# A change to a kernel

A Trainium2 kernel in raw Bass. Each change is traced through the code before it is run; then its result is given, and at the end why.

## The inputs

From the reference program:

~~~python
D_MODEL = 1024
BATCH = 1
SEQ = 1024
DEPTH = 1
DEC_BATCH = 8
DEC_SEQ = 1
PAST_LEN = 2048
PAGE_SIZE = 128
A_HEADS = 8
A_KV_HEADS = 2
A_HEAD_DIM = 64
A_GROUP = A_HEADS // A_KV_HEADS
WINDOW = 128
N_BUCKETS = 32
MAX_DISTANCE = 128
A_Q_COLS = A_HEADS * A_HEAD_DIM
A_KV_COLS = A_KV_HEADS * A_HEAD_DIM
POOL_WINDOWS = (2, 4, 8, 16)
POOL_GROUPS = 4
POOL_GROUP_W = 128
POOL_W = POOL_GROUPS * POOL_GROUP_W
POOL_BUF = 15
C_HEADS = 4
C_HEAD_DIM = 128
C_W = C_HEADS * C_HEAD_DIM
C_CHUNK = 128
N_BRANCH = 3
IN_COLS = A_Q_COLS + 2 * A_KV_COLS + POOL_W + 4 * C_W + 2 * C_HEADS + N_BRANCH * D_MODEL
PEER_HEADS = 8
PEER_DK = 256
N_KEYS = 128
N_EXPERTS = N_KEYS * N_KEYS
PEER_TOPK = 16
PEER_BLOCK = 256
EPS = 1e-6
kernel_name = "hybrid_swa_pool_mlstm_peer_step"
~~~

The reference program's inputs, by name, type and shape:

~~~text
x_prompt: float32 [1, 1024, 1024]
x_sample: float32 [8, 1, 1024]
cache_k: float32 [1, 8, 128, 2, 64]
cache_v: float32 [1, 8, 128, 2, 64]
state_pool: float32 [1, 8, 15, 512]
state_mlstm_c: float32 [1, 8, 4, 128, 128]
state_mlstm_n: float32 [1, 8, 4, 128]
state_mlstm_m: float32 [1, 8, 4]
rel_bias: float32 [32, 8]
norm1_g: float32 [1, 1024]
w_in: float32 [1, 1024, 6408]
q_norm_g: float32 [1, 64]
k_norm_g: float32 [1, 64]
attn_sink: float32 [1, 8]
w_pool: float32 [1, 4, 128, 128]
pool_scale: float32 [1, 512]
b_igate: float32 [1, 4]
b_fgate: float32 [1, 4]
h_norm_g: float32 [1, 128]
w_br_a: float32 [1, 512, 1024]
w_br_b: float32 [1, 512, 1024]
w_br_c: float32 [1, 512, 1024]
w_out: float32 [1, 1024, 1024]
norm2_g: float32 [1, 1024]
peer_wq: float32 [1, 1024, 2048]
peer_k1: float32 [1, 128, 128]
peer_k2: float32 [1, 128, 128]
peer_u: float32 [1, 16384, 1024]
peer_v: float32 [1, 16384, 1024]
~~~

## The kernel

This version passes the check below. Parts that the changes do not touch are left out, as marked.

~~~python
import math
from contextlib import ExitStack
import numpy as np
import concourse.bass as bass
from concourse import mybir
F32, U32, BF16 = mybir.dt.float32, mybir.dt.uint32, mybir.dt.bfloat16
ALU, ACT, AX = mybir.AluOpType, mybir.ActivationFunctionType, mybir.AxisListType
P = 128
D = 1024
KC = D // P
SEQ, NS = 1024, 8
TILES = SEQ // P
NT = 2
TOK = NT * P
PASSES = TILES // NT
# ... lines 16 to 21 left out
CH, CD = 4, 128
CD1 = CD + 1
PH, PK = 8, 16
# ... lines 25 to 27 left out
LOWEST = -3e38
QK0, V0, G0, PIN0, CQ0, CK0, CO0, CV0 = 0, 640, 768, 776, 1288, 1800, 2312, 2824
# ... lines 30 to 44 stand in the diff
    branch = [(("b", t, i), w * 44 / 48) for t in range(NT) for i, w in enumerate(BRANCH)]
    merge = [(("m", k, i), 72 / 48) for k in range(3 * KC) for i in range(2)]
    output = [(("o", i), 12 / 8) for i in range(NO)]
# ... lines 48 to 56 left out
    done = 0
    for p, points, upto in stretches:
        goal = sum(w for _, w in points)
        at, count = float(done), upto - done
        for key, w in points:
            at += w * count / goal
            last = min(2 * round(at / 2), upto)
            plan[p][key] = (done, last)
# ... lines 65 to 72 stand in the diff
PLAN = share_out()
ON_VECTOR = {"z": (3,), "b": (1, 5), "m": (1, 4, 6), "o": (1, 3, 5), "f": (2,)}
def vector_slots():
    own = set()
    for of_pass in PLAN:
        for key, (first, last) in of_pass.items():
            for n in range(first, last):
# ... lines 80 to 82 left out
ON_DVE = vector_slots()
PE_UPTO = [0]
# ... lines 85 to 107 left out
    def at(self, name, rounds=0):
        return self.n * rounds + self.order.index(name) + 1
# ... lines 110 to 115 left out
SMP = {"p": Steps("c_tr", "b_xtr", "b_tr", "a_bmm", "a_qtr", "a_ktr", "b_mm", "c_bc", "a_smm", "a_str", "c_hmm",
    "a_ptr", "a_pv", "sample_s", "xb_mm"),
       "a": Steps("m_sig", "c_T", "b_T", "a_kT", "c_e", "c_ln", "c_x", "a_s", "a_es", "a_p", "c_hr", "a_ya", "t_sel",
    "t_xb"),
       "v": Steps("q_sq_ready", "q_ss_ready", "q_ms40", "q_qk_scaled", "b_s1", "b_p", "c_m0", "c_abs", "c_lf0", "c_qk", "c_qk1", "c_nq", "c_nq1", "c_lf", "c_i", "c_mt",
    "c_d", "c_S", "c_den0", "c_den1", "c_denabs", "c_den2", "c_rd", "c_dg", "c_nn1", "c_nn2", "a_qT", "a_b",
# ... lines 122 to 128 left out
def build(nc, x_prompt, x_sample, cache_k, cache_v, state_pool, st_c, st_n, st_m, rel, relr, consts, rows, cols,
# ... lines 130 to 138 left out
    with ctx:
# ... lines 140 to 143 left out
        got = [s[f"got{r}"] for r in range(RING)]
        free = [s[f"free{r}"] for r in range(RING)]
        w_in = [s["w_in0"], s["w_in1"]]
        ps = ctx.enter_context(nc.psum_tensor("ps", [P, 8, 512], F32))
# ... lines 148 to 156 left out
        gates2 = sb("gates", [P, 2, NT, P])
        eidx2 = sb("eidx", [P, 2, NT, P], U32)
        dots = sb("dots", [P, RING])
        gel = sb("gel", [P, RING])
        wgt = sb("wgt", [P, RING])
        dgs = sb("dgs", [P, RING, P])
        xx = sb("xx", [P, 2 * D])
        xcur, xres = xx[:, 0:D], xx[:, D:2 * D]
# ... lines 165 to 169 left out
        xin = sb("xin", [P, NT, D])
        xT = sb("xT", [P, KC, TOK + NS])
        yT = sb("yT", [P, 12, TOK + NS])
        arena = sb("arena", [P, NT * ZW + 2048 + RING * 2 * D])
        R = sb("R", [P, 4 * D])
        wbuf = sb("wbuf", [P, 2, KC * ZC])
# ... lines 176 to 185 left out
        ring = arena[:, NT * ZW + 2048:NT * ZW + 2048 + RING * 2 * D].rearrange("p (r n) -> p r n", r=RING)
# ... lines 187 to 189 left out
        mT = R[:, 0:KC * (TOK + NS)].rearrange("p (c n) -> p c n", c=KC)
# ... lines 191 to 215 left out
        xin_s = extra[0:NS, 0:D]
# ... lines 217 to 235 left out
        selT, sel = extra[0:64, D + 128:D + 136], extra[0:NS, D + 136:D + 200]
# ... lines 237 to 252 left out
        def columns(p):
            return slice(0, NT * P + (NS if p == LAST else 0))
        def x_of(t):
            return xin[:, t, :] if t < NT else xin_s
        def xs_of(t):
            return xs[:, t, :] if t < NT else grow[0:NS, :]
# ... lines 259 to 268 stand in the diff
            def load_c(r):
# ... lines 270 to 277 left out
            sp.wait_ge(s["ycT_done"], TILES)
# ... lines 279 to 286 left out
            sp.dma_start(selT, selmat[:, 0:NS]).then_inc(s["c_load"], 16)
# ... lines 288 to 292 left out
            sp.wait_ge(s["v_shift"], TILES + 1)
# ... lines 294 to 320 left out
        def sample_tensor(pe, point):
            mm, tr = nc.tensor.matmul, nc.tensor.transpose
# ... lines 323 to 422 left out
        def sample_vector(dve, point):
            v = nc.vector
            n = PASSES + 1
            scale = float(CD) ** -0.5
# ... lines 427 to 545 left out
            dve.wait_ge(s["smp_a"], SMP["a"].at("a_es"))
            dve.wait_ge(s["smp_a"], SMP["a"].at("a_p"))
# ... lines 548 to 558 left out
            dve.wait_ge(s["smp_a"], SMP["a"].at("c_hr"))
            v.tensor_tensor(hh, hh, hr_s, ALU.mult).then_inc(s["smp_v"], SMP["v"].step("c_hy"))
            dve.wait_ge(s["smp_v"], SMP["v"].at("c_hy"))
            dve.wait_ge(s["smp_a"], SMP["a"].at("m_sig"))
# ... lines 563 to 566 left out
        def sample_experts_tensor(pe, point):
            mm = nc.tensor.matmul
            pe.wait_ge(s["q_evac"], 2 * PH * PASSES + 2)
            for k in range(2):
                last = mm(ps[0:64, 2 + k, 0:NKEY], qTsmp[:, k, :], keys[:, k, :], start=True, stop=True)
            last.then_inc(s["smp_p"], SMP["p"].step("sample_s"))
            for q in range(2):
                last = mm(ps[0:64, 6 + q, :], sel, grow[0:NS, q * 512:(q + 1) * 512], start=True, stop=True)
# ... lines 575 to 589 stand in the diff
            act.wait_ge(s["eidx_ready"], PH * LAST + 1)
            f(ssb[0:64, :, 0, :], ps[0:64, 2:4, 0:NKEY], ACT.Copy).then_inc(s["smp_a"], SMP["a"].step("t_sel"))
            act.wait_ge(s["smp_p"], SMP["p"].at("xb_mm"))
            act.wait_ge(s["scr_out"], 32 * PASSES)
            f(xin[0:64, 0, :].rearrange("p (q n) -> p q n", q=2), ps[0:64, 6:8, :], ACT.Copy).then_inc(s["smp_a"], SMP["a"].step("t_xb"))
# ... lines 595 to 602 left out
            act.wait_ge(s["esub"], PH * PASSES + 1)
            act.wait_ge(s["erec"], PH * PASSES)
# ... lines 605 to 616 stand in the diff
                search(LAST, h, lambda i: point(LAST, "e", 4 * (h - SOON[LAST]) + i))
            after = 4 * (PH - SOON[LAST])
            dve.wait_ge(s["smp_a"], SMP["a"].at("t_sel"))
            dve.wait_ge(s["eidx_ready"], PH * PASSES)
# ... lines 621 to 627 left out
            dve.wait_ge(s["smp_v"], SMP["v"].at("t_erec"))
# ... lines 629 to 660 stand in the diff
                return bass.AP(tensor=t.tensor, offset=off, ap=ap)
# ... lines 662 to 669 left out
            def gain(which, n):
                if n:
                    sp.wait_ge(s["xs_ready"], norms((n - 1) // 2, (n - 1) % 2, len(tiles_of((n - 1) // 2))))
                sp.dma_start(grow[:, :], at(gains, which * D, [[0, P], [1, D]])).then_inc(s["g_in"], 16)
            used = [None]
            def weights(src, shape, count, sem, base, per, between=(), free_after=None):
                width = int(np.prod(shape))
                def load(i, k):
                    sp.dma_start(wbuf[:, k, 0:width], src[i]).then_inc(w_in[k], 16)
                for k in range(2):
                    if used[0]:
                        sp.wait_ge(used[0][0], used[0][1 + k])
                    if k and free_after:
                        sp.wait_ge(*free_after)
                    load(k, k)
                for step in between:
                    step()
                for i in range(2, count):
                    sp.wait_ge(sem, base + per * (i - 1))
                    load(i, i % 2)
                used[0] = (sem, base + per * (count - 1), base + per * count)
            def tiles_from(a, p):
                return a[NT * p:NT * (p + 1)].rearrange("t p d -> p t d")
            def load_x(p):
                if p:
                    sp.wait_ge(s["scr_out"], 32 * p)
                sp.dma_start(xin[:, :, :], tiles_from(x_prompt, p)).then_inc(s["x_in"], 16)
                if p == LAST:
                    sp.dma_start(xin_s, x_sample).then_inc(s["xs_in"], 16)
                gain(0, 2 * p)
            def load_bias(p):
                if p == 0:
                    sp.wait_ge(s["buck_sb"], 1)
                    table = T[0:AH, 1024:1408]
                    sp.dma_start(bass.AP(tensor=biasfull.tensor, offset=0, ap=[[2 * P, AH], [AH * 2 * P, P], [1, 2 * P]]),
                                 bass.AP(tensor=table.tensor, offset=table.offset + P - 1, ap=[table.ap[0], [-1, P], [1, 2 * P]])
                                 ).then_inc(s["scratch_w"], 16)
                    sp.wait_ge(s["scratch_w"], 16)
                sp.wait_ge(s["xs_ready"], norms(p, 0, len(tiles_of(p))))
                sp.dma_start(bias, biasfull).then_inc(s["bias_in"], 16)
            def reload_x(p):
                sp.wait_ge(s["tile_v"], tile.at("L0_ready", NT * (p + 1)))
                if p == LAST:
                    sp.wait_ge(s["smp_v"], SMP["v"].at("c_y"))
                    sp.wait_ge(s["smp_a"], SMP["a"].at("a_ya"))
# ... lines 715 to 721 stand in the diff
                sp.wait_ge(s["qkn"], PASSES)
# ... lines 723 to 728 left out
                sp.dma_start(m_p, mprev[0:1, :]).then_inc(s["outs"], 16)
# ... lines 730 to 742 stand in the diff
                sp.dma_start(tiles_from(x2_scr, p), xin[:, :, :]).then_inc(s["scr_out"], 16)
                weights(w_q, (KC, P), 2 * PH, s["kq_mm"], 2 * PH * p, 1, [lambda: load_x(p + 1)] if p < LAST else [])
            sp.wait_ge(s["sample_y"], 1)
            sp.dma_start(y_s, xin_s).then_inc(s["y_out"], 16)
# ... lines 747 to 749 left out
            sp.wait_ge(s["y_out"], 16 * (TILES + 1))
        @block.tensor
        def _(pe):
            mm = nc.tensor.matmul
# ... lines 754 to 757 left out
            mm(ps[0:AH, 0, 0:384], T[0:33, 512:520], T[0:33, 0:384], start=True, stop=True).then_inc(s["buck_mm"], 1)
            pe.wait_ge(s["buck_sb"], 1)
            added = [0]
            def add_slots(last):
                for n in range(added[0], last):
# ... lines 763 to 774 stand in the diff
                if key in PLAN[p]:
                    add_slots(PLAN[p][key][0])
            def norm(p, which):
                for i, (t, rows_) in enumerate(tiles_of(p)):
# ... lines 779 to 785 left out
                pe.wait_ge(s["xT_ready"], norms(p, which, len(tiles_of(p))))
# ... lines 787 to 804 stand in the diff
                    here, before = NT * p + t + 2, NT * p + t + 1
# ... lines 806 to 826 left out
                    mm(ps[:, 7, 0:CH], tri, lf[:, CH * t:CH * t + CH], start=True, stop=True).then_inc(s["cs_mm"], 1)
# ... lines 828 to 830 left out
                    mm(ps[:, 6, :], ones[:, :], tmpi[:, 0:512], start=True, stop=True).then_inc(s["arow_mm"], 1)
# ... lines 832 to 901 left out
                done = NT * (p + 1)
# ... lines 903 to 906 left out
                pe.wait_ge(s["CT_ready"], done + 1)
# ... lines 908 to 915 left out
                pe.wait_ge(s["ycT_done"], done)
                if p == LAST:
                    pe.wait_ge(s["state_out_sb"], 1)
            def merge(p):
                m = columns(p)
                for k in range(3 * KC):
                    b = k % 3
                    n = p * UNITS + NZ + k
                    pe.wait_ge(w_in[k % 2], 16 * (n // 2 + 1))
                    pe.wait_ge(s["gated"], 3 * KC * p + k + 1)
                    wv = wbuf[:, k % 2, 0:12 * P].rearrange("p (c n) -> p c n", c=12)
# ... lines 927 to 935 left out
            def output(p):
# ... lines 937 to 954 stand in the diff
                    for k in range(2):
                        n = p * UNITS + NZ + 3 * KC + NO + 2 * h + k
                        pe.wait_ge(w_in[k], 16 * (n // 2 + 1))
                        wv = wbuf[:, k, 0:KC * P].rearrange("p (c n) -> p c n", c=KC)
# ... lines 959 to 962 left out
                def similarities(h):
                    for k in range(2):
                        pe.wait_ge(s["q_evac"], 2 * PH * p + 2 + k + 1 + 2 * h)
                        pe.wait_ge(s["s_evac"], 2 * PH * p + k + 1 + 2 * h)
# ... lines 967 to 972 left out
                for h in range(PH):
                    point(p, "f", h, 0)
                    if h + 1 < PH:
                        queries(h + 1)
                    point(p, "f", h, 1)
                    if h + 1 < PH:
                        similarities(h + 1)
                    point(p, "f", h, 2)
                    point(p, "f", h, 3)
            for p in range(PASSES):
                norm(p, 0)
                project(p)
                branches(p)
# ... lines 986 to 989 left out
                norm(p, 1)
# ... lines 991 to 997 stand in the diff
            def load_cur(g):
                act.wait_ge(s["scr_out"], 32 * (g // NT + 1))
                act.dma_start(xcur, xs_scr[g]).then_inc(s["cur_in"], 16)
            def load_res(g):
                act.wait_ge(s["scr_out"], 32 * (g // NT + 1))
                if g:
                    act.wait_ge(s["y_out"], 16 * g)
                act.dma_start(xres, x2_scr[g]).then_inc(s["res_in"], 16)
            def store_tile(g):
                act.wait_ge(s["y_final"], g + 1)
                act.dma_start(y_p[g], xres).then_inc(s["y_out"], 16)
            def point(p, *key):
                for n in range(*PLAN[p].get(key, (0, 0)), 2):
                    g, q, j, u = slot_of(n)
# ... lines 1012 to 1034 stand in the diff
                w = slice(tiles[0][0], tiles[-1][0] + 1)
                if which == 0:
                    act.wait_ge(s["x_in"], 16 * (2 * p + 1))
# ... lines 1038 to 1044 stand in the diff
                last.then_inc(s["ssq"], 1)
                act.wait_ge(s["inv_ready"], 2 * p + which + 1)
                f(rstd[:, w], inv4[:, w], ACT.Sqrt).then_inc(s["rstd_ready"], 1)
                point(p, "n", which)
                for i, (t, rows_) in enumerate(tiles):
                    act.wait_ge(s["xs_tr"], norms(p, which, i + 1))
                    b = 2 + 2 * t
                    f(xT[:, :, t * P:t * P + rows_].rearrange("p (a c) n -> p a c n", a=2),
                      ps[:, b:b + 2, :].rearrange("p a (c n) -> p a c n", c=4)[:, :, :, 0:rows_], ACT.Copy).then_inc(s["xT_ready"], 1)
            def exponents(p, h):
                act.wait_ge(s["esub"], PH * p + h + 1)
                if h or p:
                    act.wait_ge(s["erec"], PH * p + h)
                for i, t in enumerate(range(NT)):
                    e = gates2[:, p % 2, t, PK * h:PK * h + PK]
                    last = f(e, e, ACT.Exp, accum_out=esm[:, i:i + 1])
                last.then_inc(s["eexp"], 1)
            def project(p):
                tiles = tiles_of(p)
# ... lines 1064 to 1079 stand in the diff
                act.wait_ge(s["expf"], p + 1)
                f(lnf, expf, ACT.Ln, bias=1.0).then_inc(s["lnf"], 1)
                act.wait_ge(s["qkn"], p + 1)
                act.wait_ge(s["bias_in"], 16 * (p + 1))
                for t in range(NT):
                    here, before = NT * p + t + 2, NT * p + t + 1
                    act.wait_ge(s["yaT_tr"], before)
                    f(qks, z[:, t, 0:640], ACT.Copy).then_inc(s["qks_ready"], 1)
                    act.wait_ge(s["cq_tr"], before)
                    act.wait_ge(s["pooly_mm"], before)
                    f(pcs, z[:, t, PIN0:PIN0 + 1024], ACT.Copy).then_inc(s["pcs_ready"], 1)
                    act.wait_ge(s["state_mm"], before)
                    f(kcs, z[:, t, CK0:CK0 + 512], ACT.Copy, scale=float(CD) ** -0.5).then_inc(s["kcs_ready"], 1)
# ... lines 1093 to 1095 left out
                    f(qTs, ps[:, 2, :].rearrange("p (j n) -> p j n", j=4), ACT.Copy).then_inc(s["qT_ready"], 1)
                    act.wait_ge(s["pin_tr"], here)
                    act.wait_ge(s["hist_done"], before)
                    f(pinT[:, :, 16:16 + P], ps[:, 6, :].rearrange("p (j n) -> p j n", j=4), ACT.Copy).then_inc(s["pinT_ready"], 1)
                    act.wait_ge(s["ck_tr"], here)
                    act.wait_ge(s["S_mm"], before)
                    f(kcT, ps[:, 5, :], ACT.Copy).then_inc(s["kcT_ready"], 1)
# ... lines 1103 to 1133 left out
            def merge(p):
                m = columns(p)
                for k in range(3 * KC):
                    b = k % 3
                    act.wait_ge(s["gate_mm"], 3 * KC * p + k + 1)
                    act.wait_ge(s["merged"], KC * p + k // 3 + 1)
                    f(sgs[:, b, m], ps[:, 2 + 2 * b, m], ACT.Tanh, scale=0.5).then_inc(s["sig_done"], 1)
# ... lines 1141 to 1145 left out
            def find(p):
                m = slice(0, NT * P)
                def queries(h):
                    for k in range(2):
# ... lines 1150 to 1153 left out
                        f(yT[:, k, m], ps[:, 2 + k, m], ACT.Copy).then_inc(s["q_evac"], 1)
                def similarities(h):
                    if p:
                        act.wait_ge(s["idx1"], PH * p + 1)
                    for k in range(2):
                        act.wait_ge(s["s_mm"], 2 * PH * p + k + 3 + 2 * h)
                        f(sides[h][:, k, :, :], ps[:, 4 + k, m].rearrange("p (t n) -> p t n", n=P), ACT.Copy).then_inc(s["s_evac"], 1)
                queries(0)
                similarities(0)
                for h in range(PH):
                    point(p, "f", h, 0)
                    if h + 1 < PH:
                        queries(h + 1)
                    if SOON[p] < PH and h % 2:
                        exponents(p, h // 2)
                    point(p, "f", h, 1)
                    if h + 1 < PH:
                        similarities(h + 1)
                    point(p, "f", h, 2)
                    if SOON[p] == PH:
                        exponents(p, h)
                    point(p, "f", h, 3)
            for p in range(PASSES):
                norm(p, 0)
                project(p)
                branches(p)
# ... lines 1180 to 1183 left out
                norm(p, 1)
# ... lines 1185 to 1191 stand in the diff
            dve.memset(T[0:33, 512:520], NEG).then_inc(s["init_v"], 1)
# ... lines 1193 to 1203 left out
            unadded, ended = [], [0]
            def add_row(n):
# ... lines 1206 to 1208 left out
                if before:
                    dve.wait_ge(free[before[-1] % RING], before[-1] // RING + 1)
                else:
                    dve.wait_ge(s["res_in"], 16 * (g + 1))
                v.scalar_tensor_tensor(xres, ring[:, j, D:2 * D], wgt[:, j:j + 1], xres, ALU.mult, ALU.add).then_inc(free[j], 1)
# ... lines 1214 to 1220 stand in the diff
                    dve.wait_ge(free[before[-1] % RING], before[-1] // RING + 1)
# ... lines 1222 to 1241 stand in the diff
                w = slice(tiles[0][0], tiles[-1][0] + 1)
                n = 2 * p + which + 1
                dve.wait_ge(s["ssq"], n)
                v.tensor_scalar(ms4[:, w], ssq[:, w], 1.0 / D, EPS, ALU.mult, ALU.add).then_inc(s["ms_ready"], 1)
# ... lines 1246 to 1252 left out
                for t, rows_ in tiles:
                    if t == NT:
                        dve.wait_ge(s["xs_ready"], norms(p, which, t))
                    v.scalar_tensor_tensor(xs_of(t)[0:rows_, :], x_of(t)[0:rows_, :], rstd[0:rows_, t:t + 1], grow[0:rows_, :],
# ... lines 1257 to 1263 stand in the diff
                sq = R[:, 0:NT * 640].rearrange("p (t n) -> p t n", t=NT)[:, :, :]
# ... lines 1265 to 1405 left out
                done = NT * (p + 1)
# ... lines 1407 to 1428 left out
            def merge(p):
# ... lines 1430 to 1433 left out
                for k in range(3 * KC):
# ... lines 1435 to 1444 left out
                    if b == 2:
                        dve.wait_ge(s["prod"], KC * p + k // 3 + 1)
                        v.tensor_tensor(mT[:, k // 3, m], pr[:, m], sgs[:, 2, m], ALU.add).then_inc(s["merged"], 1)
                    point(p, "m", k, 1)
            def output(p):
# ... lines 1450 to 1461 stand in the diff
                ii = i16[0:rows_, 0:2 * tiles * 16].rearrange("p (k t n) -> p k t n", k=2, t=tiles)
# ... lines 1463 to 1547 left out
                v.tensor_copy(experts, eab[0:rows_, 2, 0:m].rearrange("p (t n) -> p t n", t=tiles)).then_inc(s["eidx_ready"], 1)
                if between:
                    between(3)
            def search(p, h, between):
                if p or h:
                    dve.wait_ge(s["eidx_ready"], PH * p + h)
                hold(dve, s["s_evac"], 2 * PH * p + 4 + 2 * h)
                n = PH * p + 1 + h
                count = NT
                e = gates2[:, p % 2, :, PK * h:PK * h + PK]
                topk(n, sides[h], srep, P, count, e, eidx2[:, p % 2, :, PK * h:PK * h + PK], between)
                dve.wait_ge(s["eexp"], n)
                v.reciprocal(esr[:, 0:count], esm[:, 0:count]).then_inc(s["erec"], 1)
                dve.wait_ge(s["erec"], n)
                v.tensor_tensor(e, e, esr[:, 0:count].unsqueeze(2).broadcast_to([P, count, PK]), ALU.mult).then_inc(s["gate_ready"], 1)
            def project(p):
                def at(c):
                    for t in range(NT):
                        point(p, "z", c, t)
                left = range(SOON[p - 1], PH) if p else ()
                for h in left:
                    search(p - 1, h, lambda i: at(4 * (h - SOON[p - 1]) + i))
                for c in range(4 * len(left), NZ):
                    at(c)
            def find(p):
                for h in range(SOON[p]):
                    search(p, h, lambda i: point(p, "f", h, i) if SOON[p] == PH else point(p, "f", 2 * h + i // 2, i % 2))
            for p in range(PASSES):
                norm(p, 0)
                project(p)
                branches(p)
# ... lines 1579 to 1581 left out
                output(p)
# ... lines 1583 to 1590 stand in the diff
                pool.sem_inc(s[n], 1)
# ... lines 1592 to 1633 left out
            def gather(last):
# ... lines 1635 to 1645 stand in the diff
                if p:
                    gather(PLAN[p][key][0] + RING - 2)
            for p in range(PASSES):
                for t in range(NT):
# ... lines 1650 to 1652 left out
                    shift_keys(p, t)
# ... lines 1654 to 1660 stand in the diff
    import concourse.bacc as bacc
# ... lines 1662 to 1688 left out
    w1 = np.asarray(w_in)[0]
    pts = np.cumsum([512, 128, 128, 512, 512, 512, 512, 4, 4, 512, 1024, 1024, 1024])
    aq, ak, av, pin, cq, ck, cv, ci, cf, co, ga, gb, gc = np.split(w1, pts[:-1], axis=1)
    aq = aq.reshape(D, AH, AD)[:, perm].reshape(D, 512)
# ... lines 1693 to 1705 stand in the diff
    sink = np.asarray(attn_sink)[0]
    rows = np.concatenate([np.tile(np.asarray(q_norm_g)[0], AH), np.tile(np.asarray(k_norm_g)[0], AKV), np.asarray(h_norm_g)[0],
                           np.asarray(b_igate)[0], np.asarray(b_fgate)[0], sink])[None]
# ... lines 1709 to 1745 left out
~~~

## The check

Each version is built for the chip and then run in the instruction-level simulator with its race detector on. The run must end, and the outputs must be finite and agree with the reference within bounds. A version can fail by a data race, a semaphore race, a deadlock, NaN or inf, wrong values, a read of memory that it has not written, or a refusal by the build. The simulator fills memory that was never written with NaN and refuses most reads of bytes that still belong to an earlier tile.

## Change 1, to the kernel above

~~~diff
--- before.py
+++ after.py
@@ -30,15 +30,20 @@
 ZC = 210
 NZ = 16
 ZW = ZC * NZ
-OC = 128
-NO = D // OC
+ZP = 2 * ZC
+PAIRS = NZ // 2
+OC = 256
+BLOCKS = D // OC
+NO = 2 * BLOCKS
+HALF = KC // 2
 UNITS = NZ + 3 * KC + NO + 2 * PH
 RING = 8
-SLOTS = TILES * P
+SAMPLES_AT = (TILES - 1) * P
+SLOTS = TILES * P + PK
 def tiles_before(p):
     return NT * p + (p > LAST)
 def share_out():
-    first = [(("f", h, i), w if h else 0) for h in range(PH) for i, w in enumerate(FIND)]
+    first = [(("f", h, i), w if h > 1 else 0) for h in range(PH) for i, w in enumerate(FIND)]
     search = [(("f", h, i), 52 / 16) for h in range(PH) for i in range(2)]
     start, end = [(("n", 0), 4)], [(("n", 1), 4)]
     project = [(("z", c, t), 60 / 32) for c in range(NZ) for t in range(NT)]
@@ -65,8 +70,8 @@
             done = last
         assert done == upto
     return plan
-KEPT = (48, 16, 16, 16)
-SOON = (8, 4, 4, 4)
+KEPT = (40, 16, 16, 16)
+SOON = (4, 4, 4, 4)
 SAMPLE_POINTS, TAIL_POINTS = 11, 48
 FIND = (2, 1, 2, 2)
 BRANCH = (4, 4, 2, 2, 4, 2, 6)
@@ -259,10 +264,21 @@
         def z_of(t):
             return z[:, t, :] if t < NT else zs_early
         def slot_of(n):
-            return n // P, n % P, n % RING, n // RING
+            if n < SAMPLES_AT:
+                g, q = n // P, n % P
+            elif n < SAMPLES_AT + PK:
+                g, q = TILES, n - SAMPLES_AT
+            else:
+                g, q = (n - PK) // P, (n - PK) % P
+            return g, q, n % RING, n // RING
+        def last_of(g):
+            return {TILES: SAMPLES_AT + PK, TILES - 1: SLOTS}.get(g, P * (g + 1)) - 1
         def gate_of(n):
             g, q, _, _ = slot_of(n)
-            return gates2[:, g // NT % 2, g % NT, q:q + 1]
+            return gates2[:, g // NT % 2, g % NT, q:q + 1] if g < TILES else gates2[0:PH * NS, 0, 0, q:q + 1]
+        def gated_after(n):
+            g, q, _, _ = slot_of(n)
+            return PH * (g // NT) + q // PK + 1 if g < TILES else PH * PASSES + 1
         def norms(p, which, i):
             return 2 * tiles_before(p) + which * len(tiles_of(p)) + i
         def sample_loads(sp, at):
@@ -575,15 +591,6 @@
             last.then_inc(s["smp_p"], SMP["p"].step("xb_mm"))
             for i in range(TAIL_POINTS):
                 point(LAST, "e", i)
-        def sample_add_tensor(pe):
-            mm = nc.tensor.matmul
-            pe.wait_ge(s["s_evac"], 2 * PH * PASSES + 2)
-            for j in range(PK):
-                pe.wait_ge(s["diagd"], PE_UPTO[SLOTS] + j + 1)
-                for q in range(2):
-                    last = mm(ps[0:NS, 4 + q, :], dgs[0:64, j % RING, 0:NS], ring[0:64, j % RING, D + q * 512:D + (q + 1) * 512],
-                              start=(j == 0), stop=(j == PK - 1))
-                last.then_inc(free[j % RING], 1)
         def sample_experts_scalar(act, point, exponents):
             f = nc.scalar.activation
             act.wait_ge(s["smp_p"], SMP["p"].at("sample_s"))
@@ -605,12 +612,6 @@
             f(gates2[0:64, 0, 0, 0:PK], gates2[0:64, 0, 0, 0:PK], ACT.Exp).then_inc(s["eexp"], 1)
             for i in range(after + 3, TAIL_POINTS):
                 point(LAST, "e", i)
-        def sample_add_scalar(act):
-            f = nc.scalar.activation
-            for j in range(0, PK, 2):
-                act.wait_ge(s["dotted"], SLOTS + j + 2)
-                k = j % RING
-                f(gel[0:64, k:k + 2], dots[0:64, k:k + 2], ACT.Gelu).then_inc(s["gelud"], 1)
         def sample_experts_vector(dve, topk, point, search):
             v = nc.vector
             for h in range(SOON[LAST], PH):
@@ -629,32 +630,6 @@
             v.tensor_tensor(e, e, esr[0:64, 0:1].unsqueeze(2).broadcast_to([64, 1, PK]), ALU.mult).then_inc(s["gate_ready"], 1)
             for i in range(after + 4, TAIL_POINTS):
                 point(LAST, "e", i)
-        def sample_add_vector(dve):
-            v = nc.vector
-            dve.wait_ge(s["smp_a"], SMP["a"].at("t_xb"))
-            dve.wait_ge(s["gate_ready"], PH * PASSES + 1)
-            for j in range(PK):
-                r, n = j % RING, SLOTS + j
-                dve.wait_ge(got[r], 16 * (n // RING + 1))
-                v.tensor_tensor_reduce(ring[0:64, r, 0:D], ring[0:64, r, 0:D], xin[0:64, 0, :], 1.0, 0.0, ALU.mult, ALU.add,
-                                       dots[0:64, r:r + 1]).then_inc(s["dotted"], 1)
-                if j % 2 == 1:
-                    dve.wait_ge(s["gelud"], n // 2 + 1)
-                    for q in (j - 1, j):
-                        if q >= RING:
-                            dve.wait_ge(free[q % RING], (SLOTS + q) // RING)
-                        v.tensor_scalar(dgs[0:64, q % RING, 0:NS], selT, gel[0:64, q % RING:q % RING + 1], gates2[0:64, 0, 0, q:q + 1],
-                                        ALU.mult, ALU.mult).then_inc(s["diagd"], 1)
-            for r in range(RING):
-                dve.wait_ge(free[r], (SLOTS + PK) // RING)
-            v.tensor_tensor(xin_s.rearrange("p (q n) -> p q n", q=2), xin_s.rearrange("p (q n) -> p q n", q=2),
-                            ps[0:NS, 4:6, :], ALU.add).then_inc(s["sample_y"], 1)
-        def sample_gpsimd(pool):
-            pool.wait_ge(s["eidx_ready"], PH * PASSES + 1)
-            for j in range(PK):
-                pool.wait_ge(free[j % RING], (SLOTS + j) // RING)
-                nc.gpsimd.indirect_dma_start(ring[0:64, j % RING, :], None, uv,
-                                             bass.IndirectOffsetOnAxis(ap=eidx2[0:64, 0, 0, j:j + 1], axis=0)).then_inc(got[j % RING], 16)
         @block.sync
         def _(sp):
             def at(t, off, ap):
@@ -715,7 +690,7 @@
                     sp.wait_ge(s["outs"], 16 * 6)
                 sp.dma_start(xin[:, :, :], tiles_from(x_prompt, p)).then_inc(s["x_in"], 16)
             def store_z():
-                sp.wait_ge(s["evac_a"], NZ * tiles_before(PASSES) + 4)
+                sp.wait_ge(s["evac_a"], PAIRS * tiles_before(PASSES) + 4)
                 sp.dma_start(zs_scr, zs_early).then_inc(s["zs_out"], 16)
                 sp.wait_ge(s["zs_out"], 16)
             def store_states():
@@ -730,13 +705,13 @@
             load_x(0)
             for p in range(PASSES):
                 tiles = len(tiles_of(p))
-                weights(w_z, (KC, ZC), NZ, s["z_mm"], NZ * tiles_before(p), tiles, [lambda: load_bias(p)])
+                weights(w_z, (HALF, ZP), NZ, s["z_mm"], NZ * tiles_before(p), tiles, [lambda: load_bias(p)])
                 if p == LAST:
                     store_z()
                 weights(w_merge, (12, P), 3 * KC, s["br_mm"], 3 * KC * p, 1,
                         ([store_states, lambda: sample_loads(sp, at)] if p == LAST else []) + [lambda: reload_x(p)],
                         (s["pooled_ready"], NT * (p + 1) + 1))
-                weights(w_o, (KC, OC), NO, s["o_mm"], NO * tiles_before(p), tiles)
+                weights(w_o, (HALF, OC), NO, s["o_mm"], NO * tiles_before(p), tiles)
                 gain(1, 2 * p + 1)
                 sp.wait_ge(s["xs_ready"], norms(p, 1, tiles))
                 sp.dma_start(tiles_from(xs_scr, p), xs).then_inc(s["scr_out"], 16)
@@ -763,12 +738,19 @@
                     g, q, j, u = slot_of(n)
                     if n in ON_DVE:
                         continue
-                    if q == 0 and g:
+                    if g == TILES:
+                        if q == 0:
+                            pe.wait_ge(s["s_evac"], 2 * PH * PASSES + 2)
+                    elif q == 0 and g:
                         pe.wait_ge(s["y_final"], g)
                     pe.wait_ge(s["diagd"], PE_UPTO[n + 1])
                     for half in range(2):
-                        done = mm(ps[:, half, :], dgs[:, j, :], ring[:, j, D + half * 512:D + (half + 1) * 512],
-                                  start=(q == 0), stop=(q == P - 1), skip_group_check=True)
+                        row_ = slice(D + half * 512, D + (half + 1) * 512)
+                        if g < TILES:
+                            done = mm(ps[:, half, :], dgs[:, j, :], ring[:, j, row_], start=(q == 0), stop=(q == P - 1), skip_group_check=True)
+                        else:
+                            done = mm(ps[0:NS, 4 + half, :], dgs[0:PH * NS, j, 0:NS], ring[0:PH * NS, j, row_],
+                                      start=(q == 0), stop=(q == PK - 1), skip_group_check=True)
                     done.then_inc(free[j], 1)
                 added[0] = max(added[0], last)
             def point(p, *key):
@@ -787,18 +769,20 @@
             def project(p):
                 tiles = tiles_of(p)
                 for c in range(NZ):
-                    k = c % 2
-                    pe.wait_ge(w_in[k], 16 * (p * UNITS // 2 + 1 + c // 2))
-                    wv = wbuf[:, k, :].rearrange("p (c n) -> p c n", c=KC)
+                    k, pair, half = c % 2, c // 2, c % 2
+                    pe.wait_ge(w_in[k], 16 * (p * UNITS // 2 + 1 + pair))
+                    wv = wbuf[:, k, :].rearrange("p (c n) -> p c n", c=HALF)
                     for i, (t, rows_) in enumerate(tiles):
-                        pe.wait_ge(s["evac_a"], NZ * tiles_before(p) + 4 + (c - 2) * len(tiles) + i + 1)
-                        for kc in range(KC):
-                            last = mm(ps[0:rows_, 2 + 2 * k + t if t < NT else 6 + k, 0:ZC], xT[:, kc, t * P:t * P + rows_], wv[:, kc, :],
-                                      start=(kc == 0), stop=(kc == KC - 1))
+                        if half == 0:
+                            pe.wait_ge(s["evac_a"], PAIRS * tiles_before(p) + 4 + (pair - 2) * len(tiles) + i + 1)
+                        for kc in range(HALF):
+                            last = mm(ps[0:rows_, 2 + 2 * (pair % 2) + t if t < NT else 6 + pair % 2, 0:ZP],
+                                      xT[:, HALF * half + kc, t * P:t * P + rows_], wv[:, kc, :],
+                                      start=(half == 0 and kc == 0), stop=(half == 1 and kc == HALF - 1), skip_group_check=True)
                         last.then_inc(s["z_mm"], 1)
                         point(p, "z", c, t)
             def branches(p):
-                pe.wait_ge(s["evac_a"], NZ * tiles_before(p + 1) + 4)
+                pe.wait_ge(s["evac_a"], PAIRS * tiles_before(p + 1) + 4)
                 pe.wait_ge(s["lf_ready"], p + 1)
                 pe.wait_ge(s["ones_set"], p + 1)
                 for t in range(NT):
@@ -937,18 +921,20 @@
                 tiles = tiles_of(p)
                 pe.wait_ge(s["merged"], KC * (p + 1) + 1)
                 for i in range(NO):
-                    k = i % 2
+                    k, b, half = i % 2, i // 2, i % 2
                     n = p * UNITS + NZ + 3 * KC + i
                     pe.wait_ge(w_in[k], 16 * (n // 2 + 1))
-                    wv = wbuf[:, k, 0:KC * OC].rearrange("p (c n) -> p c n", c=KC)
+                    wv = wbuf[:, k, 0:HALF * OC].rearrange("p (c n) -> p c n", c=HALF)
                     for j, (t, rows_) in enumerate(tiles):
-                        pe.wait_ge(s["x2_done"], NO * tiles_before(p) + 32 + (i - 2) * len(tiles) + j + 1)
-                        for c in range(KC):
-                            last = mm(ps[0:rows_, 2 + 2 * k + t if t < NT else 6 + k, 0:OC], mT[:, c, t * P:t * P + rows_], wv[:, c, :],
-                                      start=(c == 0), stop=(c == KC - 1))
+                        if half == 0:
+                            pe.wait_ge(s["x2_done"], BLOCKS * tiles_before(p) + 32 + (b - 2) * len(tiles) + j + 1)
+                        for c in range(HALF):
+                            last = mm(ps[0:rows_, 2 + 2 * (b % 2) + t if t < NT else 6 + b % 2, 0:OC],
+                                      mT[:, HALF * half + c, t * P:t * P + rows_], wv[:, c, :],
+                                      start=(half == 0 and c == 0), stop=(half == 1 and c == HALF - 1), skip_group_check=True)
                         last.then_inc(s["o_mm"], 1)
                     point(p, "o", i)
-                pe.wait_ge(s["x2_done"], NO * tiles_before(p + 1) + 32)
+                pe.wait_ge(s["x2_done"], BLOCKS * tiles_before(p + 1) + 32)
             def find(p):
                 m = columns(p)
                 def queries(h):
@@ -991,7 +977,6 @@
                 find(p)
             sample_experts_tensor(pe, point)
             add_slots(SLOTS)
-            sample_add_tensor(pe)
         @block.scalar
         def _(act):
             f = nc.scalar.activation
@@ -1012,23 +997,27 @@
                     if n == 0:
                         load_cur(0)
                         load_res(0)
+                    rows_ = P if g < TILES else PH * NS
                     act.wait_ge(s["dotted"], n + 2)
-                    f(gel[:, j:j + 2], dots[:, j:j + 2], ACT.Gelu).then_inc(s["gelud"], 1)
-                    if q == P - 2 and g + 1 < TILES:
-                        load_cur(g + 1)
-                    if q == RING and g:
-                        store_tile(g - 1)
-                    if q == PK - 2 and g:
-                        load_res(g)
+                    f(gel[0:rows_, j:j + 2], dots[0:rows_, j:j + 2], ACT.Gelu).then_inc(s["gelud"], 1)
+                    if g < TILES:
+                        if q == P - 2 and g + 1 < TILES:
+                            load_cur(g + 1)
+                        if q == RING and g:
+                            store_tile(g - 1)
+                        if q == PK - 2 and g:
+                            load_res(g)
                     if q % PK == 0:
-                        act.wait_ge(s["gate_ready"], PH * (g // NT) + q // PK + 1)
+                        act.wait_ge(s["gate_ready"], gated_after(n))
                     act.wait_ge(s["gelud"], n // 2 + 1)
                     for i in range(2):
-                        last = f(wgt[:, j + i:j + i + 1], gate_of(n + i), ACT.Copy, scale=gel[:, j + i:j + i + 1])
+                        last = f(wgt[0:rows_, j + i:j + i + 1], gate_of(n + i), ACT.Copy, scale=gel[0:rows_, j + i:j + i + 1])
                     last.then_inc(s["wgt_ready"], 1)
                     act.wait_ge(s["wgt_ready"], n // 2 + 1)
                     for i in range(2):
-                        if n + i not in ON_DVE:
+                        if g == TILES:
+                            f(dgs[0:rows_, j + i, 0:NS], selT, ACT.Copy, scale=wgt[0:rows_, j + i:j + i + 1]).then_inc(s["diagd"], 1)
+                        elif n + i not in ON_DVE:
                             f(dgs[:, j + i, :], ident, ACT.Copy, scale=wgt[:, j + i:j + i + 1]).then_inc(s["diagd"], 1)
             def norm(p, which):
                 tiles = tiles_of(p)
@@ -1038,7 +1027,7 @@
                     if p == LAST:
                         act.wait_ge(s["xs_in"], 16)
                 else:
-                    act.wait_ge(s["x2_done"], NO * tiles_before(p + 1) + 32)
+                    act.wait_ge(s["x2_done"], BLOCKS * tiles_before(p + 1) + 32)
                 for t, rows_ in tiles:
                     last = f(arena[0:rows_, t * D:(t + 1) * D],
                              x_of(t)[0:rows_, :], ACT.Square, accum_out=ssq[0:rows_, t:t + 1])
@@ -1064,16 +1053,18 @@
                 act.wait_ge(s["v_shift"], NT * p + 1)
                 for c in range(NZ):
                     for i, (t, rows_) in enumerate(tiles):
-                        act.wait_ge(s["z_mm"], NZ * tiles_before(p) + c * len(tiles) + i + 1)
-                        f(z_of(t)[0:rows_, c * ZC:(c + 1) * ZC], ps[0:rows_, 2 + 2 * (c % 2) + t if t < NT else 6 + c % 2, 0:ZC], ACT.Copy
-                          ).then_inc(s["evac_a"], 1)
+                        if c % 2:
+                            pair = c // 2
+                            act.wait_ge(s["z_mm"], NZ * tiles_before(p) + c * len(tiles) + i + 1)
+                            f(z_of(t)[0:rows_, pair * ZP:(pair + 1) * ZP],
+                              ps[0:rows_, 2 + 2 * (pair % 2) + t if t < NT else 6 + pair % 2, 0:ZP], ACT.Copy).then_inc(s["evac_a"], 1)
                         point(p, "z", c, t)
                     if p and c % 4 == 2 and SOON[p - 1] + c // 4 < PH:
                         exponents(p - 1, SOON[p - 1] + c // 4)
             def branches(p):
                 act.wait_ge(s["inv40"], p + 1)
                 f(r40, inv40, ACT.Sqrt).then_inc(s["r40"], 1)
-                act.wait_ge(s["evac_a"], NZ * tiles_before(p + 1) + 4)
+                act.wait_ge(s["evac_a"], PAIRS * tiles_before(p + 1) + 4)
                 f(z[:, :, CO0:CO0 + 512], z[:, :, CO0:CO0 + 512], ACT.Sigmoid).then_inc(s["co_sig"], 1)
                 act.wait_ge(s["absf"], p + 1)
                 f(expf, absf, ACT.Exp, scale=-1.0).then_inc(s["expf"], 1)
@@ -1185,7 +1176,6 @@
                 find(p)
             sample_experts_scalar(act, point, exponents)
             store_tile(TILES - 1)
-            sample_add_scalar(act)
         @block.vector
         def _(dve):
             v = nc.vector
@@ -1214,7 +1204,7 @@
             def end_tile(g):
                 while unadded:
                     add_row(unadded.pop(0))
-                last = P * (g + 1) - 1
+                last = last_of(g)
                 dve.wait_ge(free[last % RING], last // RING + 1)
                 before = [m for m in range(P * g, last) if m in ON_DVE]
                 if before:
@@ -1222,20 +1212,31 @@
                 dve.wait_ge(s["res_in"], 16 * (g + 1))
                 v.tensor_tensor(xres, psf[:, 0:D], xres, ALU.add).then_inc(s["y_final"], 1)
                 ended[0] = g + 1
+            def end_samples():
+                last = last_of(TILES)
+                dve.wait_ge(free[last % RING], last // RING + 1)
+                out = xin_s.rearrange("p (q n) -> p q n", q=2)
+                v.tensor_tensor(out, out, ps[0:NS, 4:6, :], ALU.add).then_inc(s["sample_y"], 1)
             def point(p, *key):
                 first, last = PLAN[p].get(key, (0, 0))
                 for n in range(first, last):
                     g, q, j, u = slot_of(n)
-                    if q == 0:
-                        dve.wait_ge(s["cur_in"], 16 * (g + 1))
+                    if g == TILES:
+                        rows_, x = PH * NS, xin[0:PH * NS, 0, :]
+                        if q == 0:
+                            dve.wait_ge(s["smp_a"], SMP["a"].at("t_xb"))
+                    else:
+                        rows_, x = P, xcur
+                        if q == 0:
+                            dve.wait_ge(s["cur_in"], 16 * (g + 1))
                     dve.wait_ge(got[j], 16 * (u + 1))
-                    v.tensor_tensor_reduce(ring[:, j, 0:D], ring[:, j, 0:D], xcur, 1.0, 0.0, ALU.mult, ALU.add,
-                                           dots[:, j:j + 1]).then_inc(s["dotted"], 1)
+                    v.tensor_tensor_reduce(ring[0:rows_, j, 0:D], ring[0:rows_, j, 0:D], x, 1.0, 0.0, ALU.mult, ALU.add,
+                                           dots[0:rows_, j:j + 1]).then_inc(s["dotted"], 1)
                     while unadded and unadded[0] // 2 < n // 2:
                         add_row(unadded.pop(0))
                     if n in ON_DVE:
                         unadded.append(n)
-                if first >= P * (ended[0] + 1):
+                if ended[0] < TILES - 1 and first > last_of(ended[0]):
                     end_tile(ended[0])
             def norm(p, which):
                 tiles = tiles_of(p)
@@ -1257,7 +1258,7 @@
                                            ALU.mult, ALU.mult).then_inc(s["xs_ready"], 1)
             def branches(p):
                 n = p + 1
-                dve.wait_ge(s["evac_a"], NZ * tiles_before(n) + 4)
+                dve.wait_ge(s["evac_a"], PAIRS * tiles_before(n) + 4)
                 if p == LAST:
                     dve.wait_ge(s["zs_out"], 16)
                 count = NT
@@ -1450,12 +1451,14 @@
                 tiles = tiles_of(p)
                 dve.wait_ge(s["x_in"], 16 * (2 * p + 2))
                 for i in range(NO):
-                    k = i % 2
                     point(p, "o", i)
-                    for j, (t, rows_) in enumerate(tiles):
-                        dve.wait_ge(s["o_mm"], NO * tiles_before(p) + len(tiles) * i + j + 1)
-                        o = x_of(t)[0:rows_, OC * i:OC * (i + 1)]
-                        v.scalar_tensor_tensor(o, ps[0:rows_, 2 + 2 * k + t if t < NT else 6 + k, 0:OC], 0.5, o, ALU.mult, ALU.add).then_inc(s["x2_done"], 1)
+                    if i % 2:
+                        b = i // 2
+                        for j, (t, rows_) in enumerate(tiles):
+                            dve.wait_ge(s["o_mm"], NO * tiles_before(p) + len(tiles) * i + j + 1)
+                            o = x_of(t)[0:rows_, OC * b:OC * (b + 1)]
+                            v.scalar_tensor_tensor(o, ps[0:rows_, 2 + 2 * (b % 2) + t if t < NT else 6 + b % 2, 0:OC], 0.5, o,
+                                                   ALU.mult, ALU.add).then_inc(s["x2_done"], 1)
             def topk(n, side_in, side_rep, rows_, tiles, e, experts, between=None):
                 pairs = [(k, t) for k in range(2) for t in range(tiles)]
                 vv = v16[0:rows_, 0:2 * tiles * 16].rearrange("p (k t n) -> p k t n", k=2, t=tiles)
@@ -1583,8 +1586,8 @@
                 norm(p, 1)
                 find(p)
             sample_experts_vector(dve, topk, point, search)
+            end_samples()
             end_tile(TILES - 1)
-            sample_add_vector(dve)
         @block.gpsimd
         def _(pool):
             for n in STEPS:
@@ -1635,11 +1638,14 @@
                 for n in range(fetched[0], last):
                     tile_, q, j, u = slot_of(n)
                     if q % PK == 0:
-                        pool.wait_ge(s["gate_ready"], PH * (tile_ // NT) + q // PK + 1)
+                        pool.wait_ge(s["gate_ready"], gated_after(n))
                     if u:
                         pool.wait_ge(free[j], u)
-                    g.indirect_dma_start(ring[:, j, :], None, uv,
-                                         bass.IndirectOffsetOnAxis(ap=eidx2[:, tile_ // NT % 2, tile_ % NT, q:q + 1], axis=0)
+                    if tile_ < TILES:
+                        rows_, experts = P, eidx2[:, tile_ // NT % 2, tile_ % NT, q:q + 1]
+                    else:
+                        rows_, experts = PH * NS, eidx2[0:PH * NS, 0, 0, q:q + 1]
+                    g.indirect_dma_start(ring[0:rows_, j, :], None, uv, bass.IndirectOffsetOnAxis(ap=experts, axis=0)
                                          ).then_inc(got[j], 16)
                 fetched[0] = max(fetched[0], last)
             def ahead(p, *key):
@@ -1654,7 +1660,6 @@
                     ahead(p, "b", t, 6)
                     shift_values(p, t)
             gather(SLOTS)
-            sample_gpsimd(pool)
 def kernel(x_prompt, x_sample, cache_k, cache_v, state_pool, state_mlstm_c, state_mlstm_n, state_mlstm_m, rel_bias,
            norm1_g, w_in, q_norm_g, k_norm_g, attn_sink, w_pool, pool_scale, b_igate, b_fgate, h_norm_g,
            w_br_a, w_br_b, w_br_c, w_out, norm2_g, peer_wq, peer_k1, peer_k2, peer_u, peer_v):
@@ -1693,13 +1698,13 @@
     cv = np.concatenate([cv.reshape(D, CH, CD), np.zeros((D, CH, 1), f)], 2).reshape(D, CH * CD1)
     wz = np.concatenate([aq, ak, av, ci, cf, pin, cq, ck, co, cv], 1)
     wz = np.concatenate([wz, np.zeros((D, ZW - wz.shape[1]), f)], 1)
-    wz = a(wz.reshape(KC, P, NZ, ZC).transpose(2, 1, 0, 3)).reshape(NZ, P, KC * ZC)
+    wz = a(wz.reshape(2, HALF, P, PAIRS, ZP).transpose(3, 0, 2, 1, 4)).reshape(NZ, P, HALF * ZP)
     bra = np.asarray(w_br_a)[0].reshape(AH, AD, D)[perm].reshape(512, D)
     parts = []
     for gw, bw in ((ga, bra), (gb, np.asarray(w_br_b)[0]), (gc, np.asarray(w_br_c)[0])):
         parts.append(np.concatenate([gw, bw], 0).reshape(12, P, KC, P).transpose(2, 1, 0, 3))
     wm = a(np.stack(parts, 1)).reshape(3 * KC, P, 12 * P)
-    wo = a(np.asarray(w_out)[0].reshape(KC, P, NO, OC).transpose(2, 1, 0, 3)).reshape(NO, P, KC * OC)
+    wo = a(np.asarray(w_out)[0].reshape(2, HALF, P, BLOCKS, OC).transpose(3, 0, 2, 1, 4)).reshape(NO, P, HALF * OC)
     wq = a(np.asarray(peer_wq)[0].reshape(KC, P, 2 * PH, P).transpose(2, 1, 0, 3)).reshape(2 * PH, P, KC * P)
     uv = np.concatenate([np.asarray(peer_u)[0], np.asarray(peer_v)[0]], 1)
     rel_bias = np.asarray(rel_bias)
~~~

### Trace

1. The hunks in order:
- Constants: ZP=420, PAIRS=8, OC=256, BLOCKS=4, HALF=4, SAMPLES_AT=896, SLOTS=1040; `first` is weighted only for `h > 1`.
- KEPT[0] goes 48 to 40 and SOON[0] goes 8 to 4.
- `slot_of`, `last_of`, `gate_of` and `gated_after` give slots 896..911 to the samples.
- The separate `sample_add_*` and `sample_gpsimd` blocks go, with their waits.
- Sync: `evac_a` counts and the w_z and w_o shapes.
- PE: sample slots go to banks 4 and 5; project and output run over half contractions.
- ACT: 64-row gelu, wgt and dgs for samples, reading `selT`; evacuation on odd c only.
- DVE: sample dots, `end_samples`, the `end_tile` condition, and output on odd i.
- Pool: sample gathers join the `gather` stream.
- Host: new layouts for wz and wo.

2. Weight layout. `wz.reshape(2, HALF, P, PAIRS, ZP).transpose(3, 0, 2, 1, 4)` puts unit 2·pair+half at rows half·512 + kc·128 + p. PE multiplies by `xT[:, HALF * half + kc, ...]`, so the rows match. A row is 4·420 = 1680 elements, equal to the old 8·210. For w_o, 4·256 = 1024 = 8·128. Units stay at 16, 24, 8 and 16, so the `w_in` values do not move.

3. Do the half sums survive in PSUM? Pair 0 uses banks 2, 3 (6 for the sample), pair 1 uses 4, 5 (7). `start=(half == 0 and kc == 0)` is once per bank, and interleaved slots write banks 0 and 1. The Trainium skill's PSUM page confines a start's clearing to its own bank and quadrants, so the other open sums keep their bits. A 420-column or 256-column fp32 output fits a 512-column bank.

4. Evacuation counts. At p=0, pair 0 waits for 1 and 2, pair 1 for 3 and 4, and pair 2 for 5 and 6, against a base of 4; the value 5 needs pair 0's first evacuation. In the last pass with three tiles, pair 2 first waits for base+5. ACT evacuates c=1 after z_mm base+len+i+1, when both halves are in. Output follows the same pattern with BLOCKS·tiles+32. Left-out lines could hold further uses of these counters; the printed ones agree.

5. Sample slots. Slot 896 gives g=8, q=0, j=0, u=112; 911 gives q=15, j=7, u=113; 912 gives g=7, q=0, j=0, u=114; 1039 gives q=127, j=7. `free[j]` still rises once per slot. The gather at 896 waits for gate_ready 33, and at 912 for 25. `end_samples` waits for `free[7]` >= 114, which is slot 911's increment. `end_tile(6)` waits on slot 895 and gives y_final 7 before PE's slot 912.

6. Is bank 4 or 5 still being read when sample sums start? PE waits `s_evac` >= 66, the last similarity copy; sample_s uses banks 2 and 3, xb_mm uses 6 and 7. `x` in xin[0:64] is written by `t_xb`, and DVE waits for it at q=0. ACT now reads `selT`; its load is on `c_load`, and the lines where ACT or its predecessors wait on that are left out. dgs reuse is ordered through free, got and dotted, as for other slots.

7. Can y_s's increment of `y_out` satisfy `load_res(7)`'s wait for 112? sample_y comes after DVE has dotted slot 1039. That needs earlier frees, hence ACT past slot 926, where `load_res(7)` waits. The increment arrives later, so the wait is not confused.

8. Now SOON[0]=4. DVE's find runs `for h in range(SOON[p])` with `point(p, "f", h, i) if SOON[p] == PH else point(p, "f", 2 * h + i // 2, i % 2)`. For p=0 it now takes the second form, so the keys visited are ("f", 0..7, 0..1). Which keys does the plan give pass 0? `first` builds `for i, w in enumerate(FIND)` with FIND=(2,1,2,2), so i runs 0..3; `search` builds i in range(2).

9. Which list pass 0 uses is in left-out lines 48 to 56. The printed evidence points to `first`: its mask moved to `h > 1`, which is just when head 0's gates exist once two find steps serve one search. KEPT[0]=40 also sits near the 6·7=42 units of weight left. `search` has weight at h=0 and would want slots before any gate is ready.

10. By hand with 40 slots and goal 42: ("f",2,0) is (0,2), (2,1) is empty, (2,2) is (2,4), (2,3) is (4,6); (3,0) is (6,8), (3,1) is (8,10), (3,2) is (10,12), (3,3) is (12,14); (4,0) is (14,16). ACT and PE visit all four i per head, because their find calls `point(p, "f", h, 0)` to `point(p, "f", h, 3)`. DVE visits only i=0 and 1. It dots 0, 1, 6, 7, 8, 9, then wants 14, and never visits 2..5 or 10..13.

11. Consequence. `dotted` reaches 4 after slots 0, 1, 6, 7, and ACT's slot 2 wait of 4 passes although `dots[:, 2:4]` was not computed. Whether `dots` is initialised is in left-out lines. DVE reaches `dotted` 6 with slots 8 and 9, then waits `eexp` >= 2 at the end of its search 1; behind that, slot 14 waits `got[6]` >= 32. Pool's gather of 14 waits `free[6]` >= 1, which slot 6 raises after its `diagd`. ACT's slot 6 waits `dotted` >= 8. DVE's next increment lies behind its wait for `eexp` >= 2, and ACT's `exponents(0, 1)`, which would meet it, stands behind ACT's slot 6, so the ring of waits closes.

12. Could another engine break it? Slot 2 is in the "f" set of ON_VECTOR (residue 2); if lines 80 to 82 put it in `ON_DVE`, its `free[2]` would come from `add_row`, and DVE never appends it to `unadded`. Pool's gather of slot 10 would then wait for `free[2]` for ever, before slot 14 is even fetched. Nothing else raises `dotted`. With any rounding, the number of dots falls short of the number of slots, so ACT's later waits cannot be met.

13. Forecast. The half-contraction and sample-slot work closes on the printed lines. The SOON change leaves DVE skipping planned slots in pass 0, on every schedule, if pass 0 draws from `first`, as the edit implies. The lasting failure is a wait that cannot be met; a read of unwritten `dots` may come just ahead of it if nothing initialises them. The hidden stretch lines are the main chance of a pass.

Verdict before the run: it deadlocks (chance of passing: 35 in 100).

### Result

The version read memory that it had not written, or went out of bounds.

~~~text
RuntimeError: Attempt to read data for sbuf tensor dots (id: 12) accessed memory that's uninitialized
~~~

## Trying a fix

Steps 8 to 11 found it: the message's `dots` are the columns of slots 2 and 3, read by ACT's gelu. `first` still spreads pass 0 over `FIND`'s four indices. A repair must plan only indices 0 and 1, which `SOON[0]=4` makes DVE visit.

~~~diff
--- before.py
+++ after.py
@@ -44,5 +44,5 @@
     return NT * p + (p > LAST)
 def share_out():
-    first = [(("f", h, i), w if h > 1 else 0) for h in range(PH) for i, w in enumerate(FIND)]
+    first = [(("f", h, i), sum(FIND) / 2 if h > 1 else 0) for h in range(PH) for i in range(2)]
     search = [(("f", h, i), 52 / 16) for h in range(PH) for i in range(2)]
     start, end = [(("n", 0), 4)], [(("n", 1), 4)]
~~~

Twelve weighted keys now share the 40 slots, in bursts of 2 or 4, and DVE, ACT and PE all visit them in slot order. Slot 16 falls in ("f", 4, 1), after search 1, and slot 32 in ("f", 6, 1) or near it, after search 2, so gates are ready in time. The total weight stays 42. The risk is a second fault hidden behind this one: ACT's read of `selT`, the sample slots in the tail, or heads 4 to 7 searched in pass 1. Chance of passing: 66 in 100.

The patched version passed the check.

The run confirms that planning pass 0 on two indices per head ends the failure; the patched version was not run on a chip. It cures the fault and gives up nothing of the change. That the reader was ACT's GELU of slots 2 and 3 is likely, since the message names no reader. "A repair must plan only indices 0 and 1" is too strong: DVE could visit all four. Nothing else needs mending; points 2 and 3 on PE and ACT are now empty.

## Why change 1 failed

The deciding rule is the code's: `dotted` counts dots, not slots. A count proves that a given slot was dotted only while DVE takes the slots in order and skips none, so DVE must visit every planned key that holds slots. PE need not: its `add_slots` goes on from `added[0]` and takes up the slots passed over. The original kernel was protected by `SOON[0]` = 8, which selected DVE's four-key arm.

A chip would be harmed (not run): GELU takes stale bytes, and ACT's wait for 8 dots at slot 6 cannot be met, a hang.

The trace in hindsight. Steps 8 to 11 reached the cause, and their slot numbers recount correctly. The verdict after step 13, "it deadlocks", named the wrong failure. The question is which failure ends the run, and step 11 had already shown ACT's wait at slot 2 met by dots that DVE makes before it blocks.

The step set that read aside because a fill of `dots` might be left out. The printed lines show only `dots = sb("dots", [P, RING])` and dots that write a column before its GELU; no printed line fills it, so the forecast should have followed them to a read of unwritten memory.

Lines 48 to 56 are left out, so step 9's reading, that `first` serves pass 0, is an inference in the trace and in the repair alike; the message and the pass of the patched version both bear it out. Step 12's claim about slot 10 rests on an assumption about lines 80 to 82 and was not needed: the shortfall in `dotted` alone blocks ACT later. That second failure has the same cause, and the patched version does not have it.

To carry over. When work slots are dealt out by key and a change switches one engine's loop to another set of keys, list the keys each engine visits against the plan. If a counting semaphore can be raised by the wrong slots, look for the early read it lets through before looking for the wait that starves.
